# A change to a kernel

A Trainium2 kernel in raw Bass. Each change is traced through the code before it is run; then its result is given, and at the end why.

## The inputs

From the reference program:

~~~python
D_MODEL = 1024
BATCH = 1
SEQ = 1024
DEPTH = 1
DEC_BATCH = 8
DEC_SEQ = 1
PAST_LEN = 4096
PAGE_SIZE = 128
R_HEADS = 8
R_HEAD = 64
D_R = R_HEADS * R_HEAD
W_LORA = 64
A_LORA = 64
D_SHIFT = 3 * D_R + W_LORA + A_LORA
RWKV_SPLITS = (D_R, 2 * D_R, 3 * D_R, 3 * D_R + W_LORA)
RWKV_GN_EPS = 64e-5
N_HEADS = 8
N_KV = 2
HEAD_DIM = 64
D_N = N_HEADS * HEAD_DIM
D_KV = N_KV * HEAD_DIM
CMP_LEN = 32
CMP_STRIDE = 16
CMP_RATIO = CMP_LEN // CMP_STRIDE
SEL_BLOCK = 64
SEL_RATIO = SEL_BLOCK // CMP_STRIDE
N_SELECT = 16
WINDOW = 512
Q_BLOCK = 128
N_BRANCH = 3
P_DIM = 256
NORM_EPS = 1e-6
IN_SIZES = (D_SHIFT, D_R, D_N, D_KV, D_KV, D_KV, D_KV, D_KV, D_KV, N_BRANCH * N_HEADS, D_N, 2 * D_MODEL)
IN_SPLITS = tuple(int(c) for c in np.cumsum(IN_SIZES)[:-1])
D_IN = sum(IN_SIZES)
kernel_name = 'hybrid_rwkv7_nsa_decode_step'
~~~

The reference program's inputs, by name, type and shape:

~~~text
x_prompt: float32 [1, 1024, 1024]
x_sample: float32 [8, 1, 1024]
cache_k_cmp: float32 [1, 320, 128, 2, 64]
cache_v_cmp: float32 [1, 320, 128, 2, 64]
cache_k_sel: float32 [1, 320, 128, 2, 64]
cache_v_sel: float32 [1, 320, 128, 2, 64]
cache_k_win: float32 [1, 8, 512, 2, 64]
cache_v_win: float32 [1, 8, 512, 2, 64]
state_wkv: float32 [1, 8, 8, 64, 64]
state_shift: float32 [1, 8, 1664]
page_table: int32 [8, 32]
p_prompt: float32 [1, 1, 1024, 256]
p_sample: float32 [1, 8, 1, 256]
norm_g: float32 [1, 1024]
w_in: float32 [1, 1024, 6040]
rwkv_mu: float32 [1, 1664]
rwkv_w0: float32 [1, 512]
rwkv_wB: float32 [1, 64, 512]
rwkv_a0: float32 [1, 512]
rwkv_aB: float32 [1, 64, 512]
rwkv_k_k: float32 [1, 512]
rwkv_k_a: float32 [1, 512]
rwkv_r_k: float32 [1, 8, 64]
rwkv_ln_w: float32 [1, 512]
rwkv_ln_b: float32 [1, 512]
cmp_w1: float32 [1, 2, 2, 16, 64, 64]
cmp_b1: float32 [1, 2, 64]
cmp_w2: float32 [1, 2, 64, 64]
proj_r: float32 [1, 512, 1024]
proj_n: float32 [1, 512, 1024]
w_out: float32 [1, 1024, 1024]
w_pe: float32 [1, 256, 1024]
pe_norm_g: float32 [1, 1024]
w_pg: float32 [1, 1024, 1024]
final_norm_g: float32 [1024]
~~~

## The kernel

This version passes the check below. Parts that the changes do not touch are left out, as marked.

~~~python
import itertools
from contextlib import ExitStack
import concourse.bass as bass
from concourse import mybir
F32 = mybir.dt.float32
I32 = mybir.dt.int32
ALU = mybir.AluOpType
ACT = mybir.ActivationFunctionType
AX = mybir.AxisListType
P = 128
D = 1024
KC = D // P
# ... lines 13 to 15 left out
TT = NP + NB
CG = TT // 3
HD = 64
DR = 512
NPAIR = DR // P
ZT = (3 * DR + 128) // P
OFF_ZGR = 3 * DR + 128
OFF_Q = OFF_ZGR + DR
OFF_KV = OFF_Q + DR
KVW = 6 * 128 + 24
OFF_ZGN = OFF_KV + KVW
OFF_MGR = OFF_ZGN + DR
OFF_MGN = OFF_MGR + D
NEG = -1e30
BIG = 1e30
NORM_EPS = 1e-6
GN_EPS = 64e-5
KAPPA = 0.6065306597126334
V_NG, V_MU, V_W0, V_A0, V_KK, V_KA, V_RK, V_LW, V_LB, V_B1 = 0, 8, 21, 25, 29, 33, 37, 41, 45, 49
NV = 51
class Named:
    pass
class Order:
    def __init__(self, eng, sem):
        self.eng, self.sem, self.n = eng, sem, 0
    def __call__(self, ins):
        self.n += 1
        ins.then_inc(self.sem, 1)
# ... lines 44 to 60 stand in the diff
        self.sem, self.n = sem, 0
    def __call__(self, dma):
        self.n += 1
        dma.then_inc(self.sem, 16)
    def wait(self, eng):
        eng.wait_ge(self.sem, 16 * self.n)
def bc(ap, axis, n):
    a = ap.unsqueeze(axis)
    shape = list(a.shape)
    shape[axis] = n
    return a.broadcast_to(shape)
def keep_clock(nc, k, bank, count):
    for n in range(count):
        nc.tensor.transpose(k.ps[:, bank, n % 4 * P:(n % 4 + 1) * P], k.ident[:], k.ident[:])
def sample_step(nc, k, x, o, ctx):
    NR = NB * 8
    def sb(name, shape):
        return ctx.enter_context(nc.sbuf_tensor(name, shape, F32))
    HH = HD // 2
    state = sb("s_state", [2 * NR, 2, HH, HD])
    S, T = state[:, 0], state[:, 1]
    vt = k.kvtok[0:4 * NB, NT, 0:6 * P].rearrange("p (a n) -> p a n", n=P)
    v, vi = sb("s_vec", [2 * NR, 6, HD]), sb("s_vec_v", [2 * NR, HH])
    lw, lb = sb("s_lw", [NR, HD]), sb("s_lb", [NR, HD])
    sa, out, dup = sb("s_sa", [2 * NR, HH]), sb("s_out", [NR, HD]), sb("s_dup", [NR, 2, HD])
    mean, var, sq = sb("s_mean", [NR, 1]), sb("s_var", [NR, 1]), sb("s_sq", [NR, HD])
    in_s, vt_ps, vt_o, v_out, v_in, od, oj, sqd, root, dps, dupd, dvd = (ctx.sem(n) for n in (
        "in_state", "sv_turned", "sv_copied", "sv_stored", "sv_loaded", "rs_order", "rs_join_order", "rs_sq", "rs_root", "rs_turned",
# ... lines 89 to 197 left out
    sp.dma_start(k.cw1[0][:, 0:4 * KV_HALF].rearrange("p (c n) -> p c n", c=4), rows).then_inc(k.in_kv_first, 16)
def project_tokens(nc, k, x, o):
    half, quarter, nch = KV_HALF, KVW // 4, NP // 16
    slots = (0, 1, 2, 4)
    B, C, SAMPLE = 6, 7, 5
    with Stage(nc) as ctx:
        def sb(name, shape):
            return ctx.enter_context(nc.sbuf_tensor(name, shape, F32))
        w21, w12, w22 = sb("w_kv21", [P, 4, half]), sb("w_kv12", [P, 4, half]), sb("w_kv22", [P, 4, half])
        w11 = k.cw1[0][:, 0:4 * half].rearrange("p (c n) -> p c n", c=4)
        t0 = sb("w_kv_t0", [P, 4, half])
        t1 = k.cw1[1][:, 0:4 * half].rearrange("p (c n) -> p c n", c=4)
        small = sb("p_small", [P, 512])
        t2 = [k.zT[:, 12, 0:half], k.zT[:, 12, half:2 * half], k.dist_near[:, 0:half], small[:, 0:half]]
        sums = [k.cw1[1][:, 4 * half:4 * half + 512].rearrange("p (a h n) -> p a h n", a=2, h=2)] + [
            k.kT[:, 2:4, n * 2 * P:(n + 1) * 2 * P].rearrange("p a (h n) -> p a h n", h=2) for n in (1, 2, 3)]
        pages_t = sb("pages_t", [NPAGE, NB])
        first, hid = (small[0:HD, n * 4 * NCMP:(n + 1) * 4 * NCMP].rearrange("p (a g c) -> p a g c", a=2, g=2) for n in range(2))
        in_w21, in_w12, in_w22 = ctx.sem("in_w_kv21"), ctx.sem("in_w_kv12"), ctx.sem("in_w_kv22")
        summed, copied, added, w_made, s_made = (ctx.sem(n) for n in (
            "kv_summed", "kv_copied", "kv_added", "kv_weight_sums", "kv_token_sums"))
        s_ps, s_out = ctx.sem("kv_sample_ps"), ctx.sem("kv_sample_out")
        turned, rows_a = ctx.sem("rows_turned"), ctx.sem("rows_by_act")
        in_cwa, in_cwb, in_dist, in_page = ctx.sem("in_cmp_wa"), ctx.sem("in_cmp_wb"), ctx.sem("in_dist"), ctx.sem("in_page_tabs")
        paged, pt_ps, ix_ps, rt_ps, gated, rest = (ctx.sem(n) for n in (
            "pages_float", "pages_turned", "pages_spread", "row_s_turned", "gates", "small_rows"))
        conv, fd, hd_, sd, outp, od = (ctx.sem(n) for n in (
# ... lines 225 to 231 stand in the diff
            return KV_COPIED.index((name, p)) + 1
        def add_no(name, p):
            return KV_ADDED.index((name, p)) + 1
        def tokens(j, kh, p):
            i = 2 * p + j
            return k.xnT[:, 4 * kh:4 * kh + 4, i * P:(i + 1) * P].rearrange("p (a h) n -> p a h n", a=2)
        def block_out(j, h, p):
            return k.kvtok[:, 2 * p + j, h * half:(h + 1) * half]
        @block.sync
        def _(sp):
            def weights(dst, kh, h, sem):
                for c in range(0, 4, 2):
                    r = (4 * kh + c) * P
                    lo = OFF_KV + h * half
                    sp.dma_start(dst[:, c:c + 2, :], x.w_in[0, r:r + 2 * P, lo:lo + half].rearrange("(c p) n -> p c n", p=P)
                                 ).then_inc(sem, 16)
            weights(w21, 1, 0, in_w21)
            weights(w12, 0, 1, in_w12)
            weights(w22, 1, 1, in_w22)
            one.spread(sp, 0)
            one.load(sp)
            sp.dma_start(k.pages_i[:], x.page_table).then_inc(in_page, 16)
            for n in PAGE_TABLES:
                sp.dma_start(k.tab[n][:], x.tab[n]).then_inc(in_page, 16)
            one.spread(sp, 1)
            sp.wait_ge(summed, after("P1", 3))
            sp.wait_ge(w_made, 1)
# ... lines 259 to 555 left out
def project_input(nc, k, x, o):
    ring, w_ring, cq = 4, 4, TT // 4
    order = [(n, g) for g in range(3) for n in range(Z_FIRST)]
    plain = len(order)
    done_at = [1 + order.index((n, 2)) for n in range(Z_FIRST)]
    with Stage(nc) as ctx:
        def sb(name, shape):
            return ctx.enter_context(nc.sbuf_tensor(name, shape, F32))
        rows = sb("vec_rows", [NV, P])
        xt, sq = sb("x_tok", [P, NT + 1, D]), sb("x_sq", [P, D])
        ss, sd, eps = sb("x_ss", [P, NT + 1]), sb("x_sd", [P, NT + 1]), sb("x_eps", [P, 1])
        w = sb("w_z", [P, w_ring, KC, P])
        st_rows = sb("shift_rows", [NB, ZT * P])
        st = sb("shift_T", [P, ZT, NB])
        zlast = sb("z_last", [P, ZT, NB + 1])
        d = sb("z_diff", [P, ring, TT])
        sums = sb("z_sums", [P, 4, KC // 2, P])
        tx = xt[:].rearrange("p a d -> p (a d)")[:, 0:4 * 4 * 2 * cq].rearrange("p (q c i t) -> p q c i t", q=4, c=4, i=2)
        xv = k.xnT[:].rearrange("p c (i h t) -> p c i h t", i=2, h=2)
        root_first = sb("root_first", [P, 1])
        in_vec, zeroed, made, eye_made, vec_t, vec_o = (ctx.sem(n) for n in (
            "in_vec", "const_zeroed", "const_made", "ident_made", "vec_transposed", "vec_copied"))
        in_x = [ctx.sem(f"in_x{i}") for i in range(NT + 1)]
        squared, rooted, rs_done, normed, turned, out_a, out_v = (ctx.sem(n) for n in (
            "x_squared", "x_rooted", "x_rstd", "x_normed", "x_turned", "xt_by_act", "xt_by_dve"))
        in_w = [ctx.sem(f"in_w_z{n}") for n in range(w_ring)]
        in_st, st_t, st_o, in_tabs = ctx.sem("in_shift"), ctx.sem("shift_turned"), ctx.sem("shift_copied"), ctx.sem("in_rw_tabs")
        summed, copied = ctx.sem("z_summed"), ctx.sem("z_copied")
        saved, last_t, last_o = ctx.sem("z_saved"), ctx.sem("z_last_turned"), ctx.sem("z_last_copied")
# ... lines 585 to 591 stand in the diff
                    (V_W0, x.rwkv_w0[0].rearrange("(a p) -> a p", p=P)),
                    (V_A0, x.rwkv_a0[0].rearrange("(a p) -> a p", p=P)),
                    (V_KK, x.rwkv_k_k[0].rearrange("(a p) -> a p", p=P)),
                    (V_KA, x.rwkv_k_a[0].rearrange("(a p) -> a p", p=P)),
                    (V_RK, x.rwkv_r_k[0].rearrange("(a b) p -> a (b p)", b=2)),
                    (V_LW, x.rwkv_ln_w[0].rearrange("(a p) -> a p", p=P)),
                    (V_LB, x.rwkv_ln_b[0].rearrange("(a p) -> a p", p=P)),
                    (V_B1, x.cmp_b1[0]))
        def load_vec(queue, row):
            col, src = row
            n, width = src.shape
            queue.dma_start(rows[col:col + n, 0:width], src).then_inc(in_vec, 16)
        def tokens(i):
            return NB if i == NT else P
        def pair_tile(p, j):
            return Z_TILES[Z_FIRST + 2 * p + j]
        def pair_w(p, j, half):
            return w[:, (Z_FIRST + 2 * p + j) % w_ring, 4 * half:4 * half + 4, :]
        def quarter(t, i, h):
            return k.zT[:, t, (2 * i + h) * cq:(2 * i + h + 1) * cq]
        def bank_a(p, i):
            return 2 * (p % 2) + i
        def turn_bank(i):
            return 6 if i == 0 or i > 2 else 6 - 2 * i
        @block.sync
        def _(sp):
            def weights(n):
# ... lines 619 to 959 left out
def load_side(sp, w, sems, w_rows, i):
    at = 0
    for first, width in side_columns(i // 3)[i % 3]:
        sp.dma_start(w[:, i % 2, :, at:at + width], w_rows[:, :, first:first + width]).then_inc(sems[i % 2], 16)
# ... lines 964 to 972 left out
    before = early + sum(SIDE_FIRST) + (m - 1) * sum(SIDE_SLOTS)
    n = before + sum((SIDE_LAST if m == NU else SIDE_SLOTS)[:slot])
    return SIDE_TOTAL if m == NU and slot == len(SIDE_LAST) else n
def rwkv_prompt(nc, k, x, o):
    with Stage(nc) as ctx:
# ... lines 978 to 986 left out
        w.RA, w.BK = sb("rw_RA", [P, 2, 2, 8, HD]), sb("rw_BK", [P, 2, 2, 8, HD])
        w.bon, w.oT = sb("rw_bonus", [P, 2, HT]), sb("rw_oT", [P, 2, HT])
        w.xc, w.sq = sb("rw_xc", [P, HT]), sb("rw_sq", [P, HT])
        w.Lm, w.Lb = sb("rw_Lm", [P, 2, 4, HD]), sb("rw_Lb", [P, 2, 8, HD])
        w.Gbr, w.Gka, w.Gkr = (sb(f"rw_{n}", [P, 2, 4, HD]) for n in ("Gbr", "Gka", "Gkr"))
        w.AY, w.WQ = sb("rw_AY", [P, 2, 4, 2, HD]), sb("rw_WQ", [P, 2, 4, 2, HD])
        w.V, w.B, w.K = (sb(f"rw_{n}", [P, 2, 4, HD]) for n in ("V", "B", "K"))
        w.X, w.XT, w.T1 = (sb(f"rw_{n}", [P, 8, HD]) for n in ("X", "XT", "T1"))
        w.MT, w.Ns, w.Rs = (t[:].rearrange("p (e c) n -> p e c n", e=2) for t in (w.X, w.XT, w.T1))
        w.SC = sb("rw_SC", [P, 17, HD])
        w.s_kxk, w.s_ksq, w.s_kps, w.s_rn = (sb(f"rw_s_{n}", [P, NPAIR, NB]) for n in ("kxk", "ksq", "kps", "rn"))
        w.s_wa = sb("rw_s_wa", [P, 2, NPAIR, NB])
        (s.lw, s.la, s.ssq, s.rnb, s.bonp, s.mean, s.varp, s.rsb) = (ctx.sem(f"rw_{n}_ps") for n in (
            "lora_w", "lora_a", "sumsq", "rnorm", "bonus", "mean", "var", "rstd"))
        (s.l, s.u, s.gk, s.ta, s.tv, s.tb, s.tk, s.y, s.t, s.xtp, s.x, s.wq, s.mn, s.mnr, s.step, s.o, s.st, s.side) = (
            ctx.sem(f"rw_{n}_ps") for n in ("l", "u", "gk", "ta", "tv", "tb", "tk", "y", "t", "xt", "x", "wq", "mn", "mnr", "step", "o",
                                            "state", "side"))
        (s.sgw, s.sga, s.ksqd, s.eid, s.end, s.endsd, s.exd, s.sqd, s.rnroot, s.rsroot) = (ctx.sem(f"rw_{n}_done") for n in (
            "sig_w", "sig_a", "k_squared", "ei", "en", "ends", "ex", "o_squared", "k_root", "o_root"))
        (s.a_out, s.v_out, s.b_out, s.k_out, s.y_out, s.xt_out, s.wq_out, s.o_out, s.side_out) = (
            ctx.sem(f"rw_{n}_out") for n in ("a", "v", "b", "k", "y", "xt", "wq", "o", "side"))
        (s.scan, s.kps, s.rnmax, s.rnd, s.kkd, s.ra1, s.bk1, s.bk0, s.bond, s.cent, s.vard, s.rsd, s.xnd, s.gnd, s.gno) = (
            ctx.sem(f"rw_{n}_done") for n in ("scan", "k_scale", "rn_max", "rn", "kk", "ra1", "bk1", "bk0", "bonus", "centred",
                                              "variance", "rs", "xn", "gn_scaled", "gn_gated"))
        (s.lm, s.xu, s.gbr, s.x0, s.gka, s.t_out, s.x_out, s.mnr_out, s.s_out, s.st_out) = (
            ctx.sem(f"rw_{n}_out") for n in ("lm", "xu", "gbr", "x0", "gk", "t1", "x", "mnr", "s", "st"))
        s.side_turn, s.side_kept, s.side_b = (ctx.sem(f"rw_side_{n}") for n in ("phase_ps", "kept", "odd_out"))
# ... lines 1014 to 1020 stand in the diff
            return slice(m % 2 * HT, (m % 2 + 1) * HT)
        def r_of(m):
            return k.zT[:, m // 2, tok(m)]
        def k_of(m):
            return k.zT[:, 4 + m // 2, tok(m)]
        def v_of(m):
            return k.zT[:, 8 + m // 2, tok(m)]
        def odd_raw(n):
            return w.raw[:, 2 if n == SIDE_KEPT[1] else 1, :]
        def third(g):
            return slice(g % 3 * CG, (g % 3 + 1) * CG)
        def side_home(g):
            return k.zT[:, (4, 0, 8)[g // 3 % 3] + g // 9, third(g)]
        def col(n, m):
            return k.vec[:, n + m // 2:n + m // 2 + 1]
        def chunked(ap):
            return ap.rearrange("p (c t) -> p c t", t=HD)
        def over(tab, a, b):
            return bc(bc(tab, 1, b), 1, a)
        def small():
            return k.ps[:, 4:6, 0:8:2]
        def spread_norm():
            return k.ps[:, 4:6, 0:HT // 2]
        def by_halves(ap):
            return ap.rearrange("p (r n) -> p r n", r=2)
        def lora_banks(m):
            return (0, 1) if m == 0 else (4, 5)
# ... lines 1048 to 1835 left out
class PromptPlan:
    def __init__(self):
# ... lines 1838 to 1891 left out
        for (n, br, g), m in self.freed.items():
            first = min(s for s, parts in enumerate(self.steps) for part in parts if part[0] == n and part[1] == br)
            assert m is None or where["T", self.last_piece[m]] < where["S", first], (n, br, g, m)
# ... lines 1895 to 1904 left out
    @staticmethod
# ... lines 1906 to 1910 left out
    @staticmethod
# ... lines 1912 to 1919 left out
    for n, dst in enumerate((o.sk_cmp, o.sv_cmp, o.sk_sel, o.sv_sel)):
        k.stores(sp.dma_start(dst[0].rearrange(flat), k.kvtok[0:NB, NT, n * P:(n + 1) * P]))
    for n, (dst, old) in enumerate(((o.sk_win, x.cache_k_win), (o.sv_win, x.cache_v_win))):
        k.stores(sp.dma_start(dst[0, :, 0:511].rearrange("b t g d -> b (t g d)"),
                     old[0, :, 1:512].rearrange("b t g d -> b (t g d)")))
        k.stores(sp.dma_start(dst[0, :, 511].rearrange("b g d -> b (g d)"),
                     k.kvtok[0:NB, NT, (4 + n) * P:(5 + n) * P]))
EARLY_CHUNKS = 16
def gather_chunk(pool, k, x, unit, m, dst, sem):
    cache = (x.cache_k_cmp, x.cache_v_cmp)[unit // 4]
    rows = cache[0].rearrange("n (q j) g d -> (n q) (j g d)", j=16)
    b, hf = 2 * (unit % 4) + m // 2, m % 2
    pool.indirect_dma_start(out=dst.rearrange("p q b -> p (q b)"), out_offset=None, in_=rows,
                            in_offset=bass.IndirectOffsetOnAxis(ap=k.chunk_idx[:, hf, b:b + 1], axis=0)).then_inc(sem, 16)
def early_chunk(k, m):
    return k.xnT[:].rearrange("p a t -> p (a t)")[:, 2 * m * D:2 * (m + 1) * D].rearrange("p (q b) -> p q b", b=32)
def attend_prompt(nc, k, x, o):
    plan = PromptPlan()
    NPT = AT_SLOTS
    with Stage(nc) as ctx:
        def sb(name, shape):
            return ctx.enter_context(nc.sbuf_tensor(name, shape, F32))
        probs = sb("probs", [P, AT_RING])
        spare = k.kT[:, 0:2, :].rearrange("p a n -> p (a n)")
        pt = sb("probsT", [P, NPT, 512])
        first_m, neg_m, ls = (sb(n, [P, 6 * plan.N]) for n in ("first_min", "neg_max", "row_sums"))
        scored, masked, expd, capped, coef, scaled, pt_ps, pt_a, pt_v, pvd, gatedo = (ctx.sem(n) for n in (
# ... lines 1947 to 1953 stand in the diff
            for n, br, lo, w, first, final in parts:
                for g in range(2):
                    count += 1
                    masked_at[n, br, lo, g] = count
            masked_step.append(count)
        def region(n, br, g, lo, w):
            at = plan.place[n, br, g]
            return spare[:, at - AT_RING + lo:at - AT_RING + lo + w] if at >= AT_RING else probs[:, at + lo:at + lo + w]
        def half(g):
            return slice(g * HD, (g + 1) * HD)
        def column(n, br, g):
            return 6 * n + 2 * br + g
        @block.sync
        def _(sp):
            sp.dma_start(k.xn_dram, k.xnT[:]).then_inc(xn_out, 16)
            w1 = cmp_w1_views(k, "p (j d u e) -> p j d u e", d=2)
            assert load_block_weights(sp, x, w1[0], 0, 0, CW1_SPLIT, in_w1) == BLOCK_DMAS
            assert load_block_weights(sp, x, w1[1], 0, CW1_SPLIT, 16, in_w1) == BLOCK_DMAS
            store_tokens(sp, k, x, o)
            for dh in range(2):
                for u in range(2):
                    sp.dma_start(k.w1v_dram[:, :, dh, u, :], x.cmp_w1[0, 1, u, :, 32 * dh:32 * dh + 32, :].rearrange("j d e -> d j e")
                                 ).then_inc(v_rows, 16)
            k.stores.wait(sp)
            sp.wait_ge(v_rows, 64)
            sp.wait_ge(xn_out, 16)
            sp.wait_ge(in_w1, 2 * 16 * BLOCK_DMAS)
# ... lines 1981 to 2061 left out
        def _(dve):
            exped = [0]
            def mask(s):
                dve.wait_ge(scored, s + 1)
                at = 0
                for n, br, lo, w, first, final in plan.steps[s]:
# ... lines 2068 to 2071 left out
                    for g in range(2):
# ... lines 2073 to 2075 left out
                        elif plan.freed[n, br, g] is not None:
# ... lines 2077 to 2137 left out
def load_block_weights(sp, x, w1, kv, lo, hi, sem):
    n = 0
    for i in range(4):
        for dh in range(2):
            for u in range(2):
                sp.dma_start(w1[32 * i:32 * i + 32, :, dh, u, :],
                             x.cmp_w1[0, kv, u, lo:hi, 32 * dh:32 * dh + 32, :].rearrange("j d e -> d j e")).then_inc(sem, 16)
                n += 1
    return n
BLOCK_DMAS = 16
def compress_sample(nc, k, x):
    ring, units = 4, [(kv, q) for kv in range(2) for q in range(NB // 2)]
    with Stage(nc) as ctx:
        def sb(name, shape, dt=F32):
            return ctx.enter_context(nc.sbuf_tensor(name, shape, dt))
        w1k, w1v = cmp_w1_views(k, "p (j d u e) -> p j d u e", d=2), sb("cmp_w1v", [P, 16, 2, 2, HD])
        w2 = k.cw2
        chunks = sb("chunks", [P, ring - 1, 64, 32])
        spare = k.zT[:, 8:13, :].rearrange("p a t -> p (a t)")[:, NB * 2 * P:NB * 2 * P + 2 * D]
        raw = [chunks[:, n] for n in range(ring - 1)] + [spare.rearrange("p (q b) -> p q b", b=32)]
        turned2 = sb("chunksT", [P, 2, 16, 2, 4, 32])
        xn_flat = k.xnT[:].rearrange("p a t -> p (a t)")
        ct = [turned2[:], xn_flat[:, 0:8 * D].rearrange("p (d j g m b) -> p d j g m b", d=2, j=16, g=2, b=32)]
        first, hid = sb("s_first", [HD, 1 + 4 * 256]), sb("s_hid", [HD, 1 + 4 * 256])
        kcT = sb("s_kcT", [P, 2, 256])
        in_tab, in_later, in_w, in_xn = (ctx.sem(n) for n in ("in_tab", "in_later_tabs", "in_cmp_w1v", "in_xnT"))
        in_c = [ctx.sem(f"in_chunks{n}") for n in range(ring)]
# ... lines 2165 to 2173 stand in the diff
            return k.ps[h, 4 * s:4 * s + 4, 0:256].rearrange("p i (m b) -> p i m b", b=32)
        @block.sync
        def _(sp):
            for n in CHUNK_TABLES:
                sp.dma_start(k.tab[n][:], x.tab[n]).then_inc(in_tab, 16)
            sp.wait_ge(tr, 24)
            for i in range(4):
                sp.dma_start(w1v[32 * i:32 * i + 32], k.w1v_dram).then_inc(in_w, 16)
            for n in LATER_TABLES:
                sp.dma_start(k.tab[n][:], x.tab[n]).then_inc(in_later, 16)
            sp.wait_ge(tr, 8 * NU)
            mg_rows = x.w_in[0].rearrange("(c p) n -> p c n", p=P)
            for n in range(2):
                sp.dma_start(spare[:, n * D:(n + 1) * D].rearrange("p (c n) -> p c n", n=P),
                             mg_rows[:, :, OFF_MGR + n * P:OFF_MGR + (n + 1) * P]).then_inc(k.in_mg[n], 16)
            for part in range(4):
                sp.wait_ge(parted, part + 1)
                at = slice(2 * part * D, 2 * (part + 1) * D if part < 3 else KC * TT)
                sp.dma_start(xn_flat[:, at], k.xn_dram.rearrange("p a t -> p (a t)")[:, at]).then_inc(in_xn, 16)
            sp.wait_ge(in_later, 16 * len(LATER_TABLES))
            sp.wait_ge(in_xn, 64)
        @block.gpsimd
        def _(pool):
            nc.gpsimd.memset(first[:, 0:1], 0.0).then_inc(zeroed, 1)
            nc.gpsimd.memset(hid[:, 1024:1025], 0.0).then_inc(zeroed, 1)
            nc.gpsimd.memset(k.qbd[:], 0.0).then_inc(zeroed, 1)
            for n in range(4, 4 * NU):
# ... lines 2201 to 2204 left out
        def _(pe):
            def convolve(v, part):
# ... lines 2207 to 2214 left out
                if v == NU - 1:
                    last.then_inc(parted, 1)
# ... lines 2217 to 2245 left out
            for v in range(NU):
                if v:
                    pe.wait_ge(tr, 8 * v + 7)
                else:
                    keep_clock(nc, k, 7, 20)
                    pe.wait_ge(tr_early, 4)
# ... lines 2252 to 2264 left out
                else:
                    pe.wait_ge(tr_early, 8)
# ... lines 2267 to 2278 left out
        def _(act):
# ... lines 2280 to 2290 left out
            for v in range(NU):
# ... lines 2292 to 2294 left out
                else:
                    act.wait_ge(parted, 4)
# ... lines 2297 to 2306 left out
        def _(dve):
# ... lines 2308 to 2320 left out
            def first_turn():
                for dh, late, m in itertools.product(range(2), range(2), range(4)):
# ... lines 2323 to 2325 left out
                    nc.vector.transpose(ct[0][:, dh, js, :, m, :],
                                        early_chunk(k, m).rearrange("p (j g d) b -> p d j g b", g=2, d=2)[:, dh, js]
                                        ).then_inc(tr if late else tr_early, 1)
            def hidden(v):
                if v < NU - 1:
                    dve.wait_ge(conv, v + 1)
                else:
                    dve.wait_ge(parted, 4)
# ... lines 2334 to 2412 left out
def attend_sample(nc, k, x):
    NBG, NBLK, HB = 2 * NB, 64, 32
    with Stage(nc) as ctx:
# ... lines 2416 to 2429 left out
        eq = ring_k[0:NBG, 2:4, :].rearrange("p a n -> p (a n)").rearrange("p (a b) -> p a b", b=NBLK)
        tie = ring_v[0][0:NBG].rearrange("p a n -> p (a n)").rearrange("p (a b) -> p a b", b=NBLK)
        hot = ring_k[0:NBG, 0, 0:NSLOT * NBLK].rearrange("p (a b) -> p a b", b=NBLK)
        pick = ring_k[0:NBG, 2, 0:NSLOT * NBLK].rearrange("p (a b) -> p a b", b=NBLK)
        pg, imp = sb("p_group", [P, 2, NBG]), sb("importance", [NBG, NBLK])
        pp = ring_k[0:NBG, 1, 0:257]
        rank, row = sb("rank", [NBG, NBLK]), sb("block_row", [NBG, NBLK])
        both, bothT = sb("slot_rows", [NBG, 2, NSLOT]), sb("slot_rowsT", [NSLOT, NBG])
        c_low, c_diag, c_least, c_rs = sb("c_low", [P, NQ]), sb("c_diag", [NQ, NQ]), sb("c_least", [NQ, 1]), sb("c_rsum", [P, NQ])
        g24, own, gate = sb("gate_diag", [NB, 3, NQ]), sb("gate_own", [P, 3]), sb("gate_unit", [P, 4, 3])
        ob, os_ = sb("o_gated_s", [P, 4, 3, HD]), prob[:, 0, :].rearrange("p (a d) -> p a d", d=HD)
        in_t, in_kw, in_vw, in_d, in_own, in_own1 = (ctx.sem(n) for n in (
            "in_ties", "in_wink", "in_winv", "in_sel_dist", "in_own_rows", "in_own_rows1"))
        in_k = [ctx.sem(f"in_selk{n}") for n in range(4)]
        in_v = [ctx.sem(f"in_selv{q}") for q in range(4)]
        zeroed = ctx.sem("sel_zeroed")
        od, c_lowd, c_turned, c_dgd, c_spread, c_shift, c_exp, c_sums = (ctx.sem(n) for n in (
            "chain_order", "c_low_done", "c_low_turned", "c_diag_done", "c_low_spread", "c_shifted", "c_exped", "c_sums_ps"))
        w_lowd, w_turned, w_dgd, w_spread, w_shift, w_exp, w_sums, w_done = (ctx.sem(n) for n in (
            "w_low_done", "w_low_turned", "w_diag_done", "w_low_spread", "w_shifted", "w_exped", "w_sums_ps", "w_normed"))
        pgd, pt_, dupd, dupr, rowt, rowo, rowc, sp_, idx_ok, distd = (ctx.sem(n) for n in (
            "pg_done", "pg_turned", "pages_dup", "rows_of_pages", "slots_done", "slots_turned", "slots_copied", "slots_spread", "sel_idx_ok",
            "sel_dist_done"))
        wtr, wta, wsc, gd, gp, cpv, wpv, obd = (ctx.sem(n) for n in (
            "wk_turned", "wk_copied", "w_scored", "gate_diag_done", "gate_ps", "c_values", "w_values", "s_gated"))
        ktr, kta, ktv, scd, lowd, expd, ptr_, pta, ptv, pvd = (ctx.sem(n) for n in (
            "sk_turned", "sk_by_act", "sk_by_dve", "sk_scored", "sel_low_done", "sel_exped", "prob_turned", "prob_by_act",
# ... lines 2457 to 2463 stand in the diff
            return (n // 2, slice((n % 2) * HD, (n % 2 + 1) * HD), slice(HB * t, HB * t + HB), slice(HB * (n // 8), HB * (n // 8) + HB))
        @block.sync
        def _(sp):
            sp.dma_start(kw, x.cache_k_win[0].rearrange("b (p r) g d -> p b (r g d)", r=4)).then_inc(in_kw, 16)
            sp.dma_start(tie, x.tab["tie_mask"]).then_inc(in_t, 16)
            sp.wait_ge(zeroed, 4)
            sp.dma_start(dist[0:NBG], x.tab["sel_dist"].rearrange("n (r q) -> n r q", q=P)).then_inc(in_d, 16)
            sp.dma_start(slope[0:NBG], x.tab["slope_of"].rearrange("n (u l) -> n u l", l=HB)).then_inc(in_d, 16)
            for dst, at in ((ring_k, 2 * P), (ring_v[0], 3 * P)):
                sp.dma_start(dst[NROW:P, :, 0:P], bc(k.row_s[:, at:at + P], 1, 4)).then_inc(in_own, 16)
            sp.dma_start(vw, x.cache_v_win[0].rearrange("b (p r) g d -> p b (r g d)", r=4)).then_inc(in_vw, 16)
            for n in range(2, 4):
                mg.load(sp, n)
            sp.wait_ge(wpv, 1)
            sp.wait_ge(in_own, 32)
            sp.dma_start(ring_v[1][NROW:P], ring_v[0][NROW:P]).then_inc(in_own1, 16)
            for n in range(4, KC):
                mg.load(sp, n)
            sp.wait_ge(ktr, 32)
            for u in range(2):
                load_merge_pair(sp, k, x, u)
        @block.gpsimd
        def _(pool):
            nc.gpsimd.memset(dist[:], 0.0).then_inc(zeroed, 1)
            nc.gpsimd.memset(slope[:], 0.0).then_inc(zeroed, 1)
            pool.wait_ge(zeroed, 2)
            nc.gpsimd.memset(ring_k[96:P], 0.0).then_inc(zeroed, 1)
# ... lines 2491 to 2773 left out
                dve.wait_ge(ptr_, 2 * q + 2)
                nc.vector.tensor_copy(probT[:, 4:8, :], k.ps[:, 4, :].rearrange("p (r n) -> p r n", n=P)).then_inc(ptv, 1)
            dve.wait_ge(expd, 4)
            order(nc.vector.reciprocal(inv[:], sums[:]))
            order(nc.vector.tensor_tensor(inv[:], inv[:], gate[:, :, 1], ALU.mult))
            dve.wait_ge(pvd, 4)
            order(nc.vector.tensor_tensor(ob[:, :, 1, :], k.ps[:, 5, 0:256].rearrange("p (q d) -> p q d", d=HD),
                                          bc(inv[:], 2, HD), ALU.mult))
            for n in range(2):
                nc.vector.tensor_reduce(os_[:, n, :], ob[:].rearrange("p q a d -> p d (q a)"), AX.X, ALU.add).then_inc(summed, 1)
            dve.wait_ge(turned, 1)
            for B in range(2):
                for g in range(2):
                    d, at = slice(g * HD, (g + 1) * HD), HB * (2 * B + g)
                    z = k.zgn[d, :, NP + 4 * B:NP + 4 * B + 4]
                    src = k.ps[d, 3, at:at + HB].rearrange("p (b h) -> p h b", h=8)[:, 4 * g:4 * g + 4, :]
                    order(nc.vector.tensor_tensor(z, z, src, ALU.mult))
def merge_branches(nc, k, x):
    with Stage(nc) as ctx:
        in_w, wq = k.in_merge_w, k.wq
        gate_n = ctx.enter_context(nc.sbuf_tensor("gate_n", [P, KC - 1, TT], F32))
        place = k.zT[:, 8:13, :].rearrange("p a t -> p (a t)")
        held = place[:, TT:TT + 6 * CQ].rearrange("p (b i t) -> p b i t", b=3, i=2)
        sums = place[:, 3 * TT:3 * TT + 4 * 512].rearrange("p (q n) -> p q n", q=4)
        xv = k.xnT[:].rearrange("p c (i h t) -> p c i h t", i=2, h=2)
        zv = k.zT[:, 0:8, :].rearrange("p c (i h t) -> p c i h t", i=2, h=2)
        tx = k.w_out[:].rearrange("p c n -> p (c n)")[:, 0:3 * 4 * 2 * CQ].rearrange("p (q c i t) -> p q c i t", q=3, c=4, i=2)
# ... lines 2801 to 2807 stand in the diff
            return u if u < GATE_UNITS else GATE_UNITS + 2 * (u - GATE_UNITS) + 1
        def bank_a(r, i):
            return 2 * (r % 2) + i
        def columns(i, h):
            return slice((2 * i + h) * CQ, (2 * i + h + 1) * CQ)
        def gate_block(f, i, h):
            tile = gate_n[:, f, :] if f < KC - 1 else place[:, 0:TT]
            return tile[:, columns(i, h)]
        def weights(u, j, half):
            if u < GATE_UNITS:
                return wq[:, u % 2, j, 4 * half:4 * half + 4, :]
            return wq[:, u % 2, j].rearrange("p (n c) m -> p n c m", n=2)[:, :, 2 * half:2 * half + 2, :]
        def sums_of(u, q):
            if u < GATE_UNITS:
                return sums[:, q, :].rearrange("p (c m) -> p c m", m=P)
            return sums[:, q, :].rearrange("p (n c m) -> p n c m", n=2, m=P)
        def branch_sum(q, n):
            rows = slice(2 * n, 2 * n + 2)
            return (xv[:, rows, :, 0, :], xv[:, 4 + 2 * n:6 + 2 * n, :, 0, :], zv[:, 4 * n:4 * n + 2, :, 1, :],
                    xv[:, rows, :, 1, :])[q]
        def branch(n, half, h):
            return zv[:, 4 * n + 2 * half:4 * n + 2 * half + 2, :, h, :]
        def stationary(u, n, name, c):
            j, half = {"P1": (0, 0), "P2": (0, 1), "P4": (1, 1)}.get(name, (None, None))
            if j is None:
                q = {"P5": 0, "P6": 1, "P7": 2, "P3": 3}[name]
                at = (c if u < GATE_UNITS else 2 * n + c) * P
# ... lines 2835 to 2999 left out
def finish_tokens(nc, k, x, o):
    Q, LO, NPR = D // 4, NP - 24, NT // 2
    BA, BB, BCC = (0, 1), 2, 3
    with Stage(nc) as ctx:
        def sb(name, shape):
            return ctx.enter_context(nc.sbuf_tensor(name, shape, F32))
        wo, wot, wg, we = k.w_out, sb("w_sums", [P, 3, 4, 512]), sb("w_pg", [P, KC, D]), sb("w_pe", [P, 2, D])
        gpe, gfin, pT = sb("g_pe", [P, D]), sb("g_final", [P, D]), sb("p_T", [P, 2, TT])
        h = sb("h_tok", [P, NT, D])
        pt = h[:, 4:7, :].rearrange("p a n -> p (a n)")[:, 0:(NT + 1) * 2 * P].rearrange("p (i c) -> p i c", c=2 * P)
        dead = wo[:].rearrange("p c n -> p (c n)")
        sg = dead[:, 0:4 * D].rearrange("p (s j n) -> p s j n", s=2, j=2)
        et = dead[:, 4 * D:8 * D].rearrange("p (s j n) -> p s j n", s=2, j=2)
        sums = k.ring_k[:].rearrange("p a n -> p (a n)").rearrange("p (s q c n) -> p s q c n", s=2, q=4, n=P)
        ms, mss, eps, rsm = sb("mean_sq", [P, 3, NT]), sb("mean_sq_s", [P, 3]), sb("norm_eps", [P, 1]), sb("sample_rstd", [P, 2])
        hs, ys, hsT, sgs, junk = sb("h_sample", [P, Q]), sb("y_sample", [P, Q]), sb("h_sample_T", [P, 2, P]), sb("g_sig_s", [P, Q]), sb(
            "squares_s", [P, Q])
        gpes, gfins, quad = sb("g_pe_s", [P, Q]), sb("g_final_s", [P, Q]), sb("same_row", [P, P])
        in_wg = ctx.sem("in_wg")
        in_x = [ctx.sem(f"in_xr{n}") for n in range(NT)]
        in_g, in_xs, in_p = ctx.sem("in_g"), ctx.sem("in_xs"), ctx.sem("in_p")
        zeroed, made, gains, p_t, p_o = (ctx.sem(n) for n in ("fin_zeroed", "same_row_made", "sample_gains", "p_turned", "p_copied"))
        sh_ps, sh_out, sht_ps, sht_out, se_ps, sg_ps, tot = (ctx.sem(n) for n in (
            "s_h_ps", "s_h_summed", "s_ht_ps", "s_ht_copied", "s_e_ps", "s_g_ps", "s_totals"))
        se_sq, se_root, se_rs, ssig, sgat, sge, sy0, sy_sq, sy_root, sy_rs, sy_out = (ctx.sem(n) for n in (
            "s_e_squared", "s_e_rooted", "s_e_recip", "s_sigmoid", "s_gate_e", "s_scale_e", "s_y_summed", "s_y_squared", "s_y_rooted",
            "s_y_recip", "s_y_out"))
        s_made, to_made, tg_made = ctx.sem("operand_sums"), ctx.sem("w_out_sums"), ctx.sem("w_pg_sums")
        h_ps, h_out, ht_ps, ht_out, g_ps, g_copy, g_add, sig = (ctx.sem(n) for n in (
            "h_ps", "h_summed", "ht_ps", "ht_copied", "g_ps", "g_copied", "g_added", "g_sigmoid"))
        e_ps, e_sq, e_root, e_rs, e_t = (ctx.sem(n) for n in ("e_ps", "e_squared", "e_rooted", "e_recip", "e_scaled"))
# ... lines 3031 to 3037 stand in the diff
            return slice(32 * t, 32 * (t + 1)), slice(t * Q, (t + 1) * Q)
        def part(j, half, p):
            n = p + NPR * j
            return k.mT[:, 4 * half:4 * half + 4, n * P:(n + 1) * P]
        def tile_rows(v):
            return slice(((v // 2) + NPR * (v % 2)) * P, ((v // 2) + NPR * (v % 2) + 1) * P)
        def factors(name, u):
            p, s = u % NPR, u % 2
            w = wo if u < NPR else wg
            a = BA[u % 2]
            return {"P1": (part(0, 0, p), w[:, 0:4, cols(0)], a, True),
                    "P5": (sums[:, s, 0], wot[:, 0], BCC, True),
                    "P6": (sums[:, s, 1], wot[:, 1], a, False),
                    "P2": (part(0, 1, p), w[:, 4:8, cols(0)], BB, True),
                    "P7": (sums[:, s, 2], w[:, 0:4, cols(1)], a, False),
                    "P3": (sums[:, s, 3], w[:, 4:8, cols(1)], BCC, False),
                    "P4": (part(1, 1, p), wot[:, 2], a, False)}[name]
        @block.sync
        def _(sp):
            def load_x(v):
                sp.dma_start(h[:, v, :], x.x_prompt[0, tile_rows(v), :]).then_inc(in_x[v], 16)
            sp.wait_ge(zeroed, 1)
            for t in range(4):
                sp.dma_start(hs[32 * t + 24:32 * (t + 1), :], x.x_sample[:, 0, t * Q:(t + 1) * Q]).then_inc(in_xs, 16)
            load_x(0)
            load_x(1)
            sp.dma_start(pt[:, 0:NT, :], x.p_prompt[0, 0].rearrange("(i p) c -> p i c", p=P)).then_inc(in_p, 16)
# ... lines 3065 to 3499 left out
def hybrid_trunk(nc, tables, ins, outs):
# ... lines 3501 to 3509 left out
    with ExitStack() as ctx:
# ... lines 3511 to 3564 left out
                return pr.enter_context(nc.sbuf_tensor(name, shape, F32))
            k.kvtok = psb("kvtok", [P, NT + 1, KVW])
            k.tab["page_of"] = psb("page_of", list(x.tab["page_of"].shape))
            k.dist_sel, k.dist_near = zT[:, 12, 0:W_SEL], psb("dist_near", [P, W_WIN + W_CMP])
            k.kT = psb("kT", [P, 4, NP])
            k.kcT = psb("kcT", [P, NCMP])
            k.vc = psb("vc", [NCMP, P])
            k.gates = psb("gates", [P, NT, 24])
            project_tokens(nc, k, x, o)
            attend_prompt(nc, k, x, o)
        with ExitStack() as sa:
            def ssb(name, shape, dt=F32):
                return sa.enter_context(nc.sbuf_tensor(name, shape, dt))
            for n in CHUNK_TABLES + LATER_TABLES:
                k.tab[n] = ssb(n, list(x.tab[n].shape))
            k.qbd = ssb("qbd", [P, NB, 8])
            k.s_cmp, k.s_win, k.n_win = ssb("s_cmp", [P, 2, NQ]), ssb("s_win", [P, 4, NQ]), ssb("n_win", [NB, NQ])
            q_place = zT[:, 8:12, :].rearrange("p a t -> p (a t)")
            k.vcs = q_place[:, 0:NB * 2 * P].rearrange("p (b n c) -> p b n c", b=NB, n=2)
            k.sel_idx = ssb("sel_idx", [NROW, 2 * NB], I32)
            compress_sample(nc, k, x)
            cmp_w.close()
            k.mT = ctx.enter_context(nc.sbuf_tensor("mT", [P, KC, TT], F32, side="right"))
            k.ring_k = ctx.enter_context(nc.sbuf_tensor("ring_k", [P, 4, 8 * P], F32, side="right"))
            flat = k.ring_k[:].rearrange("p a n -> p (a n)")
            k.wq = flat.rearrange("p (s j c n) -> p s j c n", s=2, j=2, n=P)
            attend_sample(nc, k, x)
        k.w_out = ctx.enter_context(nc.sbuf_tensor("w_out", [P, KC, D], F32, side="right"))
# ... lines 3593 to 3598 stand in the diff
        'rwkv_ln_b', 'cmp_w1', 'cmp_b1', 'cmp_w2', 'proj_r', 'proj_n', 'w_out', 'w_pe', 'pe_norm_g', 'w_pg',
        'final_norm_g']
_OUTS = [('y_prompt', (1, 1024, 1024)), ('y_sample', (8, 1, 1024)),
         ('pk_cmp', (1, 1, 1024, 2, 64)), ('pv_cmp', (1, 1, 1024, 2, 64)),
         ('pk_sel', (1, 1, 1024, 2, 64)), ('pv_sel', (1, 1, 1024, 2, 64)),
         ('pk_win', (1, 1, 512, 2, 64)), ('pv_win', (1, 1, 512, 2, 64)),
         ('p_wkv', (1, 1, 8, 64, 64)), ('p_shift', (1, 1, 1664)),
         ('sk_cmp', (1, 8, 1, 2, 64)), ('sv_cmp', (1, 8, 1, 2, 64)),
         ('sk_sel', (1, 8, 1, 2, 64)), ('sv_sel', (1, 8, 1, 2, 64)),
         ('sk_win', (1, 8, 512, 2, 64)), ('sv_win', (1, 8, 512, 2, 64)),
         ('s_wkv', (1, 8, 8, 64, 64)), ('s_shift', (1, 8, 1664))]
def kernel(**inputs):
    import numpy as _np
    import concourse.bacc as _bacc
    from concourse import mybir as _mybir
    from concourse.bass_utils import run_bass_kernel_spmd as _run
    nc = _bacc.Bacc("TRN2", target_bir_lowering=False, num_devices=1)
    arrays, ins, outs, tables = {}, [], [], {}
    for name in _INS:
        a = _np.ascontiguousarray(inputs[name])
        arrays[f"in_{name}_dram"] = a
        ins.append(nc.dram_tensor(f"in_{name}_dram", a.shape, _mybir.dt.from_np(a.dtype), kind="ExternalInput").ap())
    for name, shape in _OUTS:
        outs.append(nc.dram_tensor(f"out_{name}_dram", shape, F32, kind="ExternalOutput").ap())
    for name, a in shape_tables().items():
        arrays[f"table_{name}_dram"] = a
        tables[name] = nc.dram_tensor(f"table_{name}_dram", a.shape, F32, kind="ExternalInput").ap()
    hybrid_trunk(nc, tables, ins, outs)
    r = _run(nc, [arrays], core_ids=[0])
    return tuple(r.results[0][f"out_{name}_dram"] for name, _ in _OUTS)
~~~

## The check

Each version is built for the chip and then run in the instruction-level simulator with its race detector on. The run must end, and the outputs must be finite and agree with the reference within bounds. A version can fail by a data race, a semaphore race, a deadlock, NaN or inf, wrong values, a read of memory that it has not written, or a refusal by the build. The simulator fills memory that was never written with NaN and refuses most reads of bytes that still belong to an earlier tile.

## Change 1, to the kernel above

~~~diff
--- before.py
+++ after.py
@@ -44,17 +44,24 @@
         self.eng.wait_ge(self.sem, self.n)
         return ins
 class Stage(ExitStack):
+    ended = []
     def __init__(self, nc):
         super().__init__()
         self.nc, self.sems = nc, []
     def sem(self, name):
         self.sems.append(self.nc.alloc_semaphore(name))
         return self.sems[-1]
+    def block(self):
+        Stage.clear(self.nc)
+        return self.enter_context(self.nc.Block())
+    @staticmethod
+    def clear(nc):
+        if Stage.ended:
+            nc.clear_and_free_semaphores(Stage.ended)
+        Stage.ended = []
     def __exit__(self, *exc):
         done = super().__exit__(*exc)
-        if self.sems and exc[0] is None:
-            self.nc.clear_and_free_semaphores(self.sems)
-            self.nc.all_engine_barrier()
+        Stage.ended = self.sems
         return done
 class Stores:
     def __init__(self, sem):
@@ -225,7 +232,7 @@
             "cmp_conv", "cmp_first", "cmp_hidden", "cmp_silu", "cmp_out_ps", "cmp_out"))
         w1, w2 = cmp_w1_views(k, "p (a j u e) -> p a j u e", a=2), k.cw2
         one = sample_step(nc, k, x, o, ctx)
-        block = ctx.enter_context(nc.Block())
+        block = ctx.block()
         def after(name, p):
             return KV_ORDER.index((name, p)) + 1
         def copy_no(name, p):
@@ -585,7 +592,7 @@
         diffed, mixed, lora_in = ctx.sem("z_diffed"), ctx.sem("z_mixed"), ctx.sem("tanh_done")
         q_ps, q_copy, q_add, s_made, t_made, last_d = (ctx.sem(n) for n in (
             "z_pair_ps", "z_pair_copied", "z_pair_added", "z_operands", "z_input_sums", "z_last_diffed"))
-        block = ctx.enter_context(nc.Block())
+        block = ctx.block()
         w_rows = x.w_in[0].rearrange("(c p) n -> p c n", p=P)
         vec_rows = ((V_NG, x.norm_g[0].rearrange("(a p) -> a p", p=P)),
                     (V_MU, x.rwkv_mu[0].rearrange("(a p) -> a p", p=P)),
@@ -1014,7 +1021,7 @@
         s.cx, s.kpd, s.rkd, s.bad, s.ra0, s.lb = (ctx.sem(f"rw_{n}_done") for n in ("cx", "kp", "rk", "ba", "ra0", "lb"))
         s.s_lora, s.s_ssq, s.s_bon, s.s_sig, s.s_root, s.s_act, s.s_dve = (ctx.sem(f"rw_s_{n}") for n in (
             "lora_ps", "sumsq_ps", "bonus_ps", "sigmoid", "root", "kept", "order"))
-        block = ctx.enter_context(nc.Block())
+        block = ctx.block()
         def half(q):
             return slice(q * HD, (q + 1) * HD)
         def tok(m):
@@ -1947,7 +1954,7 @@
             "scored", "masked", "exped", "capped", "coef", "scaled", "pt_ps", "pt_by_act", "pt_by_dve", "pv_done",
             "o_gated"))
         xn_out, in_w1, v_rows = ctx.sem("xnT_stored"), ctx.sem("in_block_w1"), ctx.sem("cmp_w1v_rows")
-        block = ctx.enter_context(nc.Block())
+        block = ctx.block()
         masked_at, count = {}, 0
         masked_step = []
         for parts in plan.steps:
@@ -2165,9 +2172,9 @@
         zeroed, qz, tr, conv, fd, hd, sd, w2p, w2o, scd, sco = (ctx.sem(n) for n in (
             "sc_zeroed", "q_spread", "c_turned",
             "c_conv", "c_first", "c_hidden", "c_silu", "c_w2", "c_w2_out", "c_scored", "c_scores_out"))
-        block = ctx.enter_context(nc.Block())
+        parted, tr_early = ctx.sem("c_conv_parts"), ctx.sem("c_turned_early")
+        block = ctx.block()
         NU = len(units)
-        parted, tr_early = ctx.sem("c_conv_parts"), ctx.sem("c_turned_early")
         def by_block(ap):
             return ap.rearrange("p (m i b) -> p i m b", i=4, b=32)
         def conv_out(h, s):
@@ -2457,7 +2464,7 @@
             "prob_by_dve", "sel_values"))
         summed, turned = ctx.sem("s_units_summed"), ctx.sem("s_units_turned")
         mg = MergeGates(nc, k, x, ctx, (6, 7), place[:, 2 * D:4 * D].rearrange("p (r c n) -> p r c n", r=2, n=P))
-        block = ctx.enter_context(nc.Block())
+        block = ctx.block()
         k_rows, v_rows = (c[0].rearrange("n (q r) g d -> (n q) (r g d)", r=8) for c in (x.cache_k_sel, x.cache_v_sel))
         def unit(q, t):
             n = VALUE_UNITS[q][t]
@@ -2801,7 +2808,7 @@
         in_wo = ctx.sem("in_w_out")
         summed, copied, added, gated, sigd, joined, s_made, tx_made, tz_made = (ctx.sem(n) for n in (
             "m_summed", "m_copied", "m_added", "m_gated", "m_sigmoid", "m_joined", "m_operands", "m_input_sums", "m_branch_sums"))
-        block = ctx.enter_context(nc.Block())
+        block = ctx.block()
         def unit_of(r):
             return (r, 0) if r < GATE_UNITS else (GATE_UNITS + (r - GATE_UNITS) // 2, (r - GATE_UNITS) % 2)
         def last_round(u):
@@ -3031,7 +3038,7 @@
         gm_p, gm_v, y0_p, y0_v, y_sq, y_mid, y_root, y_rs, y_out = (ctx.sem(n) for n in (
             "gated_pool", "gated_dve", "y_summed_pool", "y_summed_dve", "y_squared", "y_half_mean", "y_rooted", "y_recip", "y_out"))
         gm_l, y0_l = ctx.sem("gated_last"), ctx.sem("y_summed_last")
-        block = ctx.enter_context(nc.Block())
+        block = ctx.block()
         def cols(n):
             return slice(n * 512, (n + 1) * 512)
         def quarter(t):
@@ -3593,6 +3600,8 @@
         merge_branches(nc, k, x)
         early.close()
         finish_tokens(nc, k, x, o)
+        Stage.clear(nc)
+        nc.all_engine_barrier()
 _INS = ['x_prompt', 'x_sample', 'cache_k_cmp', 'cache_v_cmp', 'cache_k_sel', 'cache_v_sel', 'cache_k_win',
         'cache_v_win', 'state_wkv', 'state_shift', 'page_table', 'p_prompt', 'p_sample', 'norm_g', 'w_in',
         'rwkv_mu', 'rwkv_w0', 'rwkv_wB', 'rwkv_a0', 'rwkv_aB', 'rwkv_k_k', 'rwkv_k_a', 'rwkv_r_k', 'rwkv_ln_w',
~~~

### Trace

1. The hunks, in the diff's order.
   - `Stage`: adds class list `ended`, `block()` and `clear()`. `__exit__` no longer clears, frees or runs a barrier; it stores `Stage.ended = self.sems`.
   - `project_tokens`, `project_input`, `rwkv_prompt`, `attend_prompt`: `ctx.enter_context(nc.Block())` becomes `ctx.block()`.
   - `compress_sample`: the same, and `parted, tr_early` are now allocated before the block rather than after.
   - `attend_sample`, `merge_branches`, `finish_tokens`: `ctx.block()`.
   - `hybrid_trunk`: a final `Stage.clear(nc)` and `nc.all_engine_barrier()`.
   No buffer, bank, shape, index or compute instruction changes.

2. The old order for stages A then B was: A's Block closes, A's semaphores are cleared and freed, an all-engine barrier runs, B allocates, B's Block opens. The new order is: A's Block closes, `ended = A.sems`, B allocates all its semaphores, `clear` emits the clear of A's, B's Block opens. No barrier stands between the clear and B's instructions.

3. Can B increment a semaphore that is about to be cleared? B's names come from `self.nc.alloc_semaphore(name)` while A's are still allocated, so the two sets are disjoint. An engine that runs ahead into B while the clearing engine is still at A's clear touches only B's set and the persistent set (`k.in_mg`, `k.in_kv_first`, `k.stores` and others), which `Stage.sem` never registered. The question closes on the allocation order.

4. Who may reuse A's numbers? Stage C, whose `ctx.sem` calls run after B's `block()` freed them. C's first increment lies in C's Block. The clear of A's numbers was issued ahead of B's body on the clearing engine, and C's body starts after B's Block has closed. First trip: `project_input` ends, `rwkv_prompt` allocates fresh numbers, then clears. Middle trip: `project_tokens` may take `project_input`'s numbers, cleared one whole Block earlier. Last trip: `finish_tokens` clears `merge_branches`' set, and the trunk clears the set of `finish_tokens`. Each reuse is one Block join behind its clear.

5. Is the clear ordered after A's last waits? In the old code the clear also followed `super().__exit__` directly, with no explicit barrier in between. The join at the close of the Block was what ordered it, and that join is still there, since `block()` enters the Block on the same ExitStack and it is popped first. DMA increments that a stage leaves unwaited would have met the old clear just as early. The new clear is no earlier in any engine's stream.

6. Did the removed barrier guard data? SBUF tensors of A are released when A's ExitStack unwinds, and B's tensors may lie on the same bytes. B's first writes, such as `weights(w21, 1, 0, in_w21)` in `project_tokens` or `nc.gpsimd.memset(first[:, 0:1], 0.0)` in `compress_sample`, come after A's Block has closed. The removed barrier came after the join and after the clear; between the two stood only the clear. With the join kept, data accesses of A and B stay ordered. Nothing printed issues compute between the stages outside a Block.

7. A semaphore allocated after `block()` inside the same stage could receive a freed number whose clear is unordered with its use. In `compress_sample`, `parted` and `tr_early` were such names: DVE increments `tr_early` in `first_turn`, and the clear would be unordered with `pe.wait_ge(tr_early, 4)`. The hunk moves both above `block()`. In `project_tokens`, `sample_step(nc, k, x, o, ctx)` takes its semaphores before `block()`. In `attend_sample`, `MergeGates(nc, k, x, ctx, ...)` also stands before. In `rwkv_prompt` the last printed allocation, `s.s_lora` onward, precedes the block, and in `finish_tokens` so does `gm_l, y0_l`. Whether left-out lines inside a block call `ctx.sem` cannot be seen; no printed line does.

8. Does `nc.Block()` itself take a just-freed number? It is constructed after `Stage.clear`. If it allocated from the same pool, its join could meet the clear. The printed lines do not show such an allocation, and the Trainium skill does not say. This remains a small risk.

9. Two stages' semaphores are now live together, against the 256 on the core, of which some are reserved. `rwkv_prompt` prints 8 + 18 + 10 + 9 + 15 + 10 + 3 + 6 + 7 = 86. `project_input` prints about 6 + 9 + 7 + 4 + 4 + 2 + 3 + 3 + 6, or 44 (with `NT` = 8), giving 130 together. `project_tokens` prints about 3 + 5 + 2 + 2 + 4 + 6 and a further dozen, plus 12 or more of `sample_step`, perhaps 50 to 75, so the peak pair is about 136 to 165. `attend_sample` at about 75 with `compress_sample` at about 23 is smaller, and so is `merge_branches` with `finish_tokens`. Persistent ones come on top. The total stays under 256, though the number reserved by the runtime or builder is not printed.

10. Is any stage's list lost? `ended` is overwritten at each exit, so a Stage that never calls `block()` would drop the previous list uncleared. All eight printed `with Stage(nc)` functions now call it: `project_input`, `rwkv_prompt`, `project_tokens`, `attend_prompt`, `compress_sample`, `attend_sample`, `merge_branches`, `finish_tokens`. Each `clear` resets the list to `[]`, so nothing is freed twice. The first stage meets an empty list and `if Stage.ended` skips the call.

11. `Stage.ended = []` inside the static method assigns the class attribute, and `self.sems` is a per-instance list, so B's later appends do not enter A's list. By the time of `clear`, B's names sit in `B.sems` only. That aliasing question closes on `self.nc, self.sems = nc, []`.

12. End of the kernel: `finish_tokens` exits, its Block closes, `Stage.clear(nc)` clears its set and a barrier follows, in the shape of the old ending. Every semaphore is back at zero for another run.

13. Weighing: the riskiest new access is the clear of A's semaphores running beside B's body. It closes on B's allocations standing before `block()`, with the moved `parted, tr_early` line as the decisive case, and on the join of B's Block before C reuses the numbers. Residual risks are unseen late allocations, the semaphore budget and the internals of the Block. The forecast is that the version should pass.

Verdict before the run: it passes the check (chance of passing: 82 in 100).

### Result

The version passed the check. It also gave the right result on a Trainium2 chip.

## Why change 1 passed

A near version failed with a semaphore race:

~~~text
SemaphoreRace: PE (I-14124) waits for semaphore $160 c_turned_early >= 4 but is not ordered after Pool (I-13958) (cleared it to 0), which can make it false again: on hardware the wait may pass before that, after it, or never.
~~~

From that version to this one:

~~~diff
--- before.py
+++ after.py
@@ -2173,7 +2173,7 @@
             "sc_zeroed", "q_spread", "c_turned",
             "c_conv", "c_first", "c_hidden", "c_silu", "c_w2", "c_w2_out", "c_scored", "c_scores_out"))
+        parted, tr_early = ctx.sem("c_conv_parts"), ctx.sem("c_turned_early")
         block = ctx.block()
         NU = len(units)
-        parted, tr_early = ctx.sem("c_conv_parts"), ctx.sem("c_turned_early")
         def by_block(ap):
             return ap.rearrange("p (m i b) -> p i m b", i=4, b=32)
~~~

`clear_and_free_semaphores(Stage.ended)` now runs with no barrier after it, and the engines enter the next stage's body at once. That is safe only if nothing in that body uses a number which this same clear frees without being ordered after the clear. The line that keeps it right in `compress_sample` is `parted, tr_early = ctx.sem("c_conv_parts"), ctx.sem("c_turned_early")`, placed before `block = ctx.block()`. Both names are then taken while the ended stage still holds its numbers.

In the near version the same line stood after `ctx.block()`, so it could receive a number just freed. The message shows it: PE waits for `$160 c_turned_early >= 4` but is not ordered after Pool (I-13958), which cleared that semaphore to 0. The wait is `pe.wait_ge(tr_early, 4)`; the increments come from `first_turn` on DVE. Nothing orders that wait after Pool's clear, which could fall after the wait has passed and make it false again. That `$160` came out of the freed list follows from that clear: the message names it among the semaphores which Pool set to 0, ahead of the wait, and the only printed clear is that of `Stage.ended`.

Numbers freed before stage B's Block are taken again by stage C at the earliest, after that Block has closed. That its close joins the engines is inferred from the clean run. The rule comes from the code and the message: a reused semaphore needs its clear ordered before its first use.

The trace in hindsight. The forecast was right. Step 7 decided it, with the mechanism that the near version's message shows; steps 3 and 4 give the rule behind it. Step 9 miscounts. "a further dozen" in `project_tokens`: six more are printed, `conv, fd, hd_, sd, outp, od`, making 28, or 40 with the 12 of `sample_step`. "`compress_sample` at about 23" is 4 + 4 + 11 + 2 = 21. "`attend_sample` at about 75" has 61 printed; the rest would be a guess at `MergeGates`. Its 86, 44 and 130 hold. Its peak pair of "about 136 to 165" does not: `rwkv_prompt` with `project_tokens` and `sample_step` prints 86 + 40 = 126, so the largest printed pair is the 130. Step 12's "Every semaphore is back at zero" is not shown: `clear` covers only those registered by `Stage.sem`. Steps 3, 5 and 6 rest on unprinted persistent allocations or Block internals. The pass settles late allocations, the budget and the Block doubt of step 8 for this build.

To carry over. When the barrier after a semaphore clear-and-free is dropped, check that every semaphore used in the next block is allocated before the free or has its clear ordered before its first use, and that a freed number is used again only after a join or a wait that orders it after its clear.
